# Conditioning-sum path for ten shift/scale pairs: 32-column matmuls, a ScalarE copy and two transposes, with the slot schedule adjusted

A Trainium2 kernel in raw Bass, reviewed for correctness before it was run.

## The reference

~~~python
import jax, jax.numpy as jnp
from jax import lax
import numpy as np
D_MODEL = 2048
BATCH = 1
SEQ = 256
DEPTH = 2
CHUNK = 64
N_EVEN = (DEPTH + 1) // 2
N_ODD = DEPTH // 2
POOL_WIDTH = D_MODEL // 2
POOL_WINDOWS = (2, 4, 8, 16)
POOL_GROUP = POOL_WIDTH // len(POOL_WINDOWS)
GLA_HEADS = 4
GLA_DV = (D_MODEL // 2) // GLA_HEADS
GLA_DK = GLA_DV // 2
GLA_GATE_RANK = 16
GLA_TAU = 16.0
OFF_Q = POOL_WIDTH
OFF_K = OFF_Q + GLA_HEADS * GLA_DK
OFF_V = OFF_K + GLA_HEADS * GLA_DK
OFF_R = OFF_V + GLA_HEADS * GLA_DV
OFF_LR = OFF_R + GLA_HEADS * GLA_DV
P_AB = OFF_LR + GLA_GATE_RANK
MIX_AB = POOL_WIDTH + GLA_HEADS * GLA_DV
ATT_HEADS = 16
ATT_HEAD_DIM = D_MODEL // ATT_HEADS
ATT_PAST_CHUNKS = 8
REL_CLIP = 256
FFN_DIM = 5504
CONV_WIDTH = 3
ALPHA = (2.0 * DEPTH) ** 0.25
BETA = (8.0 * DEPTH) ** -0.25
LN_EPS = 1e-5
kernel_name = "hybrid_pool_gla_chunkattn_deepnorm_adaln"
def layer_norm(x, g, b):
    xf = x.astype(jnp.float32)
    mu = jnp.mean(xf, axis=-1, keepdims=True)
    var = jnp.mean(jnp.square(xf - mu), axis=-1, keepdims=True)
    return ((xf - mu) * lax.rsqrt(var + LN_EPS)).astype(x.dtype) * g + b
def multiscale_pool(u, w_pool, pool_scale):
    S_ = u.shape[1]
    uf = u.astype(jnp.float32)
    cs = jnp.cumsum(uf, axis=1)
    t = jnp.arange(1, S_ + 1, dtype=jnp.float32)
    outs = []
    for gi, w in enumerate(POOL_WINDOWS):
        sl = slice(gi * POOL_GROUP, (gi + 1) * POOL_GROUP)
        cs_g = cs[:, :, sl]
        lagged = jnp.pad(cs_g[:, :S_ - w, :], ((0, 0), (w, 0), (0, 0)))
        count = jnp.minimum(t, float(w))[None, :, None]
        d = (cs_g - lagged) / count - uf[:, :, sl]
        outs.append(jnp.einsum('bsc,cd->bsd', d.astype(u.dtype), w_pool[gi]))
    return jnp.concatenate(outs, axis=-1) * pool_scale
def gla_chunked(q, k, v, log_a):
    B_, S_, H, DK = q.shape
    DV = v.shape[-1]
    nc = S_ // CHUNK
    def blocks(t):
        return t.astype(jnp.float32).reshape(B_, nc, CHUNK, H, t.shape[-1]).transpose(1, 0, 3, 2, 4)
    qb = blocks(q) * (DK ** -0.5)
    kb, vb, gb = blocks(k), blocks(v), blocks(log_a)
    b = jnp.cumsum(gb, axis=3)
    b_last = b[:, :, :, -1:, :]
    q_dec = qb * jnp.exp(b)
    k_inv = kb * jnp.exp(-b)
    k_dec = kb * jnp.exp(b_last - b)
    causal = jnp.tril(jnp.ones((CHUNK, CHUNK), dtype=bool))
    scores = jnp.where(causal, jnp.einsum('nbhid,nbhjd->nbhij', q_dec, k_inv), 0.0)
    o_intra = jnp.einsum('nbhij,nbhjv->nbhiv', scores, vb)
    decay = jnp.exp(b_last)
    def step(state, inp):
        q_n, k_n, v_n, decay_n = inp
        o_inter = jnp.einsum('bhid,bhdv->bhiv', q_n, state)
        state = decay_n[:, :, 0, :, None] * state + jnp.einsum('bhjd,bhjv->bhdv', k_n, v_n)
        return state, o_inter
    state0 = jnp.zeros((B_, H, DK, DV), jnp.float32)
    _, o_inter = lax.scan(step, state0, (q_dec, k_dec, vb, decay))
    o = o_intra + o_inter
    return o.transpose(1, 0, 3, 2, 4).reshape(B_, S_, H, DV)
def even_mixer(u, w_in, w_gate_lr, b_gate, gla_norm_g, w_pool, pool_scale, w_out):
    B_, S_, _ = u.shape
    z = u @ w_in
    q = z[..., OFF_Q:OFF_K].reshape(B_, S_, GLA_HEADS, GLA_DK)
    k = z[..., OFF_K:OFF_V].reshape(B_, S_, GLA_HEADS, GLA_DK)
    v = z[..., OFF_V:OFF_R].reshape(B_, S_, GLA_HEADS, GLA_DV)
    r = z[..., OFF_R:OFF_LR]
    gate_pre = z[..., OFF_LR:] @ w_gate_lr + b_gate
    log_a = (jax.nn.log_sigmoid(gate_pre.astype(jnp.float32)) / GLA_TAU).reshape(B_, S_, GLA_HEADS, GLA_DK)
    o = gla_chunked(q, k, v, log_a)
    mu = jnp.mean(o, axis=-1, keepdims=True)
    var = jnp.mean(jnp.square(o - mu), axis=-1, keepdims=True)
    o = ((o - mu) * lax.rsqrt(var + LN_EPS)).reshape(B_, S_, GLA_HEADS * GLA_DV).astype(u.dtype)
    y_b = jax.nn.silu(r) * (o * gla_norm_g)
    y_a = multiscale_pool(z[..., :POOL_WIDTH], w_pool, pool_scale)
    return jnp.concatenate([y_a, y_b], axis=-1) @ w_out
def chunk_band_attention(q, k, v, rel_bias):
    B_, S_, H, dh = q.shape
    nc = S_ // CHUNK
    pad = ATT_PAST_CHUNKS * CHUNK
    band = pad + CHUNK
    kp = jnp.pad(k, ((0, 0), (pad, 0), (0, 0), (0, 0)))
    vp = jnp.pad(v, ((0, 0), (pad, 0), (0, 0), (0, 0)))
    qi = jnp.arange(CHUNK)[:, None]
    kj = jnp.arange(band)[None, :]
    rel = jnp.clip(pad + qi - kj, -REL_CLIP, REL_CLIP) + REL_CLIP
    bias = rel_bias[:, rel].astype(jnp.float32)
    scale = dh ** -0.5
    def one_chunk(n):
        start = n * CHUNK
        q_n = lax.dynamic_slice_in_dim(q, start, CHUNK, axis=1)
        k_n = lax.dynamic_slice_in_dim(kp, start, band, axis=1)
        v_n = lax.dynamic_slice_in_dim(vp, start, band, axis=1)
        s = jnp.einsum('blhd,bjhd->bhlj', q_n, k_n).astype(jnp.float32) * scale + bias
        s = jnp.where(kj >= pad - start, s, -1e30)
        p = jax.nn.softmax(s, axis=-1).astype(v.dtype)
        return jnp.einsum('bhlj,bjhd->blhd', p, v_n)
    out = lax.map(one_chunk, jnp.arange(nc))
    return out.transpose(1, 0, 2, 3, 4).reshape(B_, S_, H * dh)
def odd_mixer(u, w_qkv, rel_bias, w_o):
    B_, S_, _ = u.shape
    qkv = (u @ w_qkv).reshape(B_, S_, 3, ATT_HEADS, ATT_HEAD_DIM)
    attn = chunk_band_attention(qkv[:, :, 0], qkv[:, :, 1], qkv[:, :, 2], rel_bias)
    return attn @ w_o
def conv_ffn(u, w_up, conv_w, conv_b, w_down):
    S_ = u.shape[1]
    h = u @ w_up
    a, g = h[..., :FFN_DIM], h[..., FFN_DIM:]
    gp = jnp.pad(g, ((0, 0), (CONV_WIDTH - 1, 0), (0, 0)))
    gc = conv_b
    for i in range(CONV_WIDTH):
        gc = gc + gp[:, i:i + S_, :] * conv_w[i]
    return (jax.nn.gelu(gc) * a) @ w_down
def setup_inputs(seed: int = 0) -> dict:
    key = jax.random.key(seed)
    ks = jax.random.split(key, 20)
    D = D_MODEL
    def nrm(k, shape, scale):
        return jax.random.normal(k, shape, jnp.float32) * scale
    return {
        "x": nrm(ks[0], (BATCH, SEQ, D), 1.0),
        "c": nrm(ks[1], (BATCH, D), 1.0),
        "w_ada": nrm(ks[2], (DEPTH, D, 6 * D), 0.2 * D ** -0.5),
        "b_ada": nrm(ks[3], (DEPTH, 6 * D), 0.01),
        "ln_g": 1.0 + nrm(ks[4], (DEPTH, 2, D), 0.02),
        "ln_b": nrm(ks[5], (DEPTH, 2, D), 0.02),
        "w_in_ab": nrm(ks[6], (N_EVEN, D, P_AB), D ** -0.5),
        "w_gate_lr": nrm(ks[7], (N_EVEN, GLA_GATE_RANK, GLA_HEADS * GLA_DK), GLA_GATE_RANK ** -0.5),
        "b_gate": nrm(ks[8], (N_EVEN, GLA_HEADS * GLA_DK), 0.1),
        "gla_norm_g": 1.0 + nrm(ks[9], (N_EVEN, GLA_HEADS * GLA_DV), 0.02),
        "w_pool": nrm(ks[10], (N_EVEN, len(POOL_WINDOWS), POOL_GROUP, POOL_GROUP), POOL_GROUP ** -0.5),
        "pool_scale": 1.0 + nrm(ks[11], (N_EVEN, POOL_WIDTH), 0.02),
        "w_out_ab": nrm(ks[12], (N_EVEN, MIX_AB, D), BETA * MIX_AB ** -0.5),
        "w_qkv": nrm(ks[13], (N_ODD, D, 3 * D), D ** -0.5),
        "rel_bias": nrm(ks[14], (N_ODD, ATT_HEADS, 2 * REL_CLIP + 1), 0.5),
        "w_o": nrm(ks[15], (N_ODD, D, D), BETA * D ** -0.5),
        "w_up": nrm(ks[16], (DEPTH, D, 2 * FFN_DIM), D ** -0.5),
        "conv_w": nrm(ks[17], (DEPTH, CONV_WIDTH, FFN_DIM), CONV_WIDTH ** -0.5),
        "conv_b": nrm(ks[18], (DEPTH, FFN_DIM), 0.02),
        "w_down": nrm(ks[19], (DEPTH, FFN_DIM, D), BETA * FFN_DIM ** -0.5),
    }
def reference(x, c, w_ada, b_ada, ln_g, ln_b, w_in_ab, w_gate_lr, b_gate, gla_norm_g, w_pool,
              pool_scale, w_out_ab, w_qkv, rel_bias, w_o, w_up, conv_w, conv_b, w_down):
    cond = jax.nn.silu(c)
    for l in range(DEPTH):
        mod = (cond @ w_ada[l] + b_ada[l])[:, None, :]
        sh1, sc1, g1, sh2, sc2, g2 = jnp.split(mod, 6, axis=-1)
        u = x * (1.0 + sc1) + sh1
        if l % 2 == 0:
            e = l // 2
            y = even_mixer(u, w_in_ab[e], w_gate_lr[e], b_gate[e], gla_norm_g[e],
                           w_pool[e], pool_scale[e], w_out_ab[e])
        else:
            o = l // 2
            y = odd_mixer(u, w_qkv[o], rel_bias[o], w_o[o])
        x = layer_norm(ALPHA * x + (1.0 + g1) * y, ln_g[l, 0], ln_b[l, 0])
        u = x * (1.0 + sc2) + sh2
        y = conv_ffn(u, w_up[l], conv_w[l], conv_b[l], w_down[l])
        x = layer_norm(ALPHA * x + (1.0 + g2) * y, ln_g[l, 1], ln_b[l, 1])
    return x
_drawn_inputs = setup_inputs
def setup_inputs(seed=0):
    import zlib
    import numpy as np
    out = dict(_drawn_inputs(seed))
    spreads = {}
    factors = {'b_ada': 5.477,
     'w_gate_lr': 3.425,
     'b_gate': 8.0,
     'gla_norm_g': 8.0,
     'pool_scale': 8.0,
     'conv_b': 8.0}
    for name, (base, spread) in spreads.items():
        noise = np.random.default_rng([zlib.crc32(name.encode()), seed]).standard_normal(out[name].shape)
        drawn = base * np.exp(spread * noise) if base else spread * noise
        out[name] = __import__('jax').numpy.asarray(drawn.astype(out[name].dtype))
    for name, factor in factors.items():
        out[name] = (out[name] * factor).astype(out[name].dtype)
    return out
~~~

## The kernel before

This version passed the check below.

Parts that the change does not touch are left out, as marked.

~~~python
import concourse.bass as bass
from concourse import mybir
from contextlib import ExitStack
D = 2048
S = 256
P = 128
F = 5504
KT = D // P
NT = S // P
NCOL = 512
UNIT = 2048
CH = 64
POOL_W = D // 2
WINDOWS = (2, 4, 8, 16)
PG = POOL_W // len(WINDOWS)
GH, GDV, GDK, GRANK, GTAU = 4, 256, 128, 16, 16.0
OFF_Q = POOL_W
OFF_K = OFF_Q + GH * GDK
OFF_V = OFF_K + GH * GDK
OFF_R = OFF_V + GH * GDV
OFF_LR = OFF_R + GH * GDV
AH, AD = 16, 128
REL = 256
DEPTH = 2
ALPHA = (2.0 * DEPTH) ** 0.25
EPS = 1e-5
FT = F // P
FT_A = 20
FT_B = FT - FT_A
NEG = -1e30
RAW_SLOTS, HL_SLOTS, ADA_SLOTS, ADA_FIRST = 4, 2, 4, 8
CONST_COLS = 2 * P
BAND = 3 * P
# ... lines 34 to 50 left out
IN_ORDER = [(Q, 0), (K, 0), (V0, 0), (Q, 1), (K, 1), (V0, 1)]
# ... lines 52 to 54 left out
PART_CHUNKS = [Q, K, V0, V1, R0, R1, P0, P1]
PART_BANKS = {c: 2 * (n % 3) for n, c in enumerate(PART_CHUNKS[:6])} | {P0: 0, P1: 2}
PART_SLOT = {IN_ORDER.index((c, 1)): n for n, c in enumerate(PART_CHUNKS)}
FULL_CHUNKS = [Q, K, R0, R1, P0, P1, V0, V1]
FULL_BANKS = {c: 2 * (n % 2) for n, c in enumerate(FULL_CHUNKS)}
FULL_SLOT = {IN_ORDER.index((c, 3)): n for n, c in enumerate(FULL_CHUNKS)}
IN_UNITS, FRONT_UNITS = 32, 48
OUT_ORDER = [(c, j) for c in (0, 1, 2) for j in (0, 1)] + [(c, j) for c in (0, 1, 2) for j in (2, 3)]
OUT_ORDER += [(3, j) for j in range(4)]
OUT_BANKS = (0, 2, 4, 0)
Y_LAST = {((0, "out"), 3): 1, ((0, "down_b"), 3): 2, ((1, "o"), 3): 3, ((1, "down_b"), 3): 4}
OUT_LAST = {IN_UNITS + OUT_ORDER.index((c, 3)): c for c in range(4)}
LR_SLOT, GATE_SLOT = 17, 19
# ... lines 68 to 70 left out
POOL_MEAN = {26: (0, 1), 28: (2, 3)}
POOL_MAP = {27: (0, 1), 29: (2, 3)}
Y_B_T = {36: (4, 5), 37: (6, 7)}
UP_ORDER = [(0, 0), (1, 0), (0, 1), (1, 1), (2, 0), (2, 1)] + [(c, j) for j in (2, 3) for c in (0, 1, 2)]
UP_BANKS = (2, 0, 6)
UP_END = {UP_ORDER.index((c, 3)): c for c in range(3)}
UP_TOKEN = 3
AFFINE_AT = [(4, 3), (5, 3), (6, 3), (6, 5)]
UP_ROUND = (2, 0, 4)
DOWN_BANKS = {"down_a": (4, 2, 0, 4), "down_b": (2, 0, 4, 2)}
def up_t(layer, name, c):
    n = c - UP_TOKEN if name == "up_a" else c
    at = (FT_A // 2 - UP_TOKEN + FT_B // 2 + 1) * layer + n + (FT_A // 2 - UP_TOKEN if name == "up_b" else 0)
    return n, at, UP_ROUND[2 * n % 3], UP_ROUND[(2 * n + 1) % 3]
QKV_FIRST = [(c, j) for j in range(4) for c in (0, 1)]
QKV_UNITS, ATT_UNITS = 48, 64
QKV_COLS = [4 * s + g for g in range(4) for s in range(3)]
O_ORDER = [(0, 0), (0, 1), (0, 2), (1, 0), (1, 1), (1, 2), (0, 3), (1, 3)] + [(c, j) for c in (2, 3) for j in range(4)]
O_LAST = {c: QKV_UNITS + O_ORDER.index((c, 3)) for c in range(4)}
HEAD_SLOT = [12 * (h // 4) + 8 + (h % 4) * (2 if h < 12 else 1) for h in range(AH)]
SLOT_T = {a: h for h, a in enumerate(HEAD_SLOT)}
SLOT_S = {a + 1: h for h, a in enumerate(HEAD_SLOT)}
SLOT_PT = {a + 3: h for h, a in enumerate(HEAD_SLOT)}
SLOT_PV = {a + 4: h for h, a in enumerate(HEAD_SLOT)}
ADA_PAIRS = [(0, 0, g) for g in range(4)] + [(0, 2, n) for n in range(2)] + [(0, 3, g) for g in range(4)]
ADA_PAIRS += [(0, 5, n) for n in range(2)] + [(1, 0, g) for g in range(4)] + [(1, 3, g) for g in range(2)]
ADA_PAIRS += [(1, 2, n) for n in range(2)] + [(1, 3, g) for g in (2, 3)] + [(1, 5, n) for n in range(2)]
LATE_PAIRS = (8, 9)
UP_PIECES = {0: {1: (2, 3), 5: (4, 5), 8: (6, 7)}, 1: {1: (2, 3), 2: (4, 5), 3: (6, 7)}}
AFTER_UP = {0: 8, 1: 22}
def ada_plan():
    PH = plan()
    at = {}
    def fill(m, first, counts):
        left = [(m + k, r) for k in range(sum(counts) // KT) for r in range(KT)]
        for s, n in enumerate(counts):
            at[first + s] = at.get(first + s, []) + left[:n]
            left = left[n:]
        assert not left
    fill(1, -1, [4] * 4)
    fill(2, 3, [3, 3, 3, 3, 2, 2])
    fill(3, 9, [3, 3, 3, 3, 2, 2])
    fill(4, 15, [2, 2, 3, 2, 2, 3, 2, 2, 3, 2, 2, 3, 2, 2, 2, 1, 1, 1, 1, 2, 4, 4, 3, 3, 1, 3, 1, 3, 1, 1])
    first = PH[0, "up_a"]["unit"]
    fill(8, first - 4, [2, 2, 0, 0, 3, 3, 3, 3])
    fill(9, first + 4, [5, 5, 6])
    for m, layer in ((10, 0), (22, 1)):
        first = PH[layer, "up_a"]["unit"]
        fill(m, first + 16, [1, 2, 1] * 4)
        fill(m + 1, first + 28, [1, 2, 1] * 4)
    first = PH[0, "down_a"]["unit"] + 3
    for m in range(12, 16):
        fill(m, first + KT * (m - 12), [1] * KT)
    fill(16, first + 64, [1, 1, 1, 2, 1, 1, 1, 1, 1, 2, 1, 1, 1, 1])
    fill(17, first + 78, [2, 2, 2, 2, 2, 2, 1, 1, 1, 1])
    first = PH[1, "qkv"]["unit"]
    for n, m in enumerate((18, 19, 20, 21)):
        fill(m, first + (4, 18, 32, 45)[n], [1, 2, 1] * 4)
    ends = {m: max(s for s in at if (m, KT - 1) in at[s]) for m in range(1, len(ADA_PAIRS))}
    sum_at = {m: s + 2 for m, s in ends.items()}
    sum_at |= {m: ends[m] + 1 for m in LATE_PAIRS} | {1: 2, 2: 12, 3: 16, 6: 39}
    sums, number = {}, {(0, 0): 0}
    for m in range(1, len(ADA_PAIRS)):
        for k in range(2 if ADA_PAIRS[m][1] in (2, 5) else 1):
            sums.setdefault(sum_at[m] + k, []).append((m, k))
            number[m, k] = len(number)
    assert [r for s in sorted(at) for r in at[s]] == [(m, r) for m in range(1, len(ADA_PAIRS)) for r in range(KT)]
    return at, sums, number
def build(nc, A, out):
    f32, f32r, i32 = mybir.dt.float32, mybir.dt.float32r, mybir.dt.int32
    ALU = mybir.AluOpType
    ACT = mybir.ActivationFunctionType
    AX = mybir.AxisListType
    PH = plan()
    ctx = ExitStack()
    with ctx:
        used = [2048]
        def region(size):
            at = used[0]
            used[0] += (size + 31) // 32 * 32
            return at
        def place(name, shape, at, dt=f32):
            return nc.alloc_sbuf_tensor_at(name, shape, dt, offset=at)
        raw = place("w_raw", [P, RAW_SLOTS, UNIT], region(RAW_SLOTS * UNIT * 4))
        whi = place("w_hi", [P, HL_SLOTS, UNIT], region(HL_SLOTS * UNIT * 4), f32r)
# ... lines 156 to 217 left out
        C_CONV = 2 * 96
        C_POOL = C_CONV + DEPTH * 4 * FT
        C_NORM = C_POOL + 8
        C_LNG = C_NORM + 8
        C_LNB = C_LNG + 64
# ... lines 223 to 232 left out
        pair = [ctx.enter_context(nc.psum_tensor(f"banks{i}", [P, 2, NCOL], f32)) for i in (0, 2, 4)]
        bank = [pair[i // 2][:, i % 2, :] for i in range(6)]
        bank += [ctx.enter_context(nc.psum_tensor(f"bank{i}", [P, NCOL], f32)) for i in (6, 7)]
        T = bank[4:6]
        ada_p = bank[6]
        def att_o(h):
            return bank[7] if h < 12 else T[0]
        sems = {}
        def sem(name):
            if name not in sems:
                sems[name] = ctx.enter_context(nc.semaphore(name))
            return sems[name]
        w_loaded = [sem(f"w_loaded{i}") for i in range(RAW_SLOTS)]
        w_hi = sem("w_hi_done")
        w_lo = sem("w_lo_done")
        wh_used = sem("w_hi_used")
        w_used = sem("w_used")
        acc_free = sem("acc_free")
        a_loaded = [sem(f"ada_loaded{i}") for i in range(ADA_FIRST)]
        a_step = sem("ada_step")
        a_sum = sem("ada_summed")
        a_out = sem("ada_out")
        A0 = ADA_FIRST
        def ada_slot(m, r):
            if m < 4:
                return r % ADA_FIRST, 2 * m + r // ADA_FIRST + 1
            return r % ADA_SLOTS, 8 + (m - 4) * (KT // ADA_SLOTS) + r // ADA_SLOTS + 1
        def ada_row_at(slot):
            return ada_w[:, slot, :] if slot < ADA_SLOTS else ada_more[:, slot - ADA_SLOTS, :]
        t_full = sem("t_full")
        t_free = sem("t_free")
        u32_done = sem("u32_done")
        u_hi_done = sem("u_hi_done")
        u_ready = sem("u_ready")
        U_FIRST, U_MIX, U_LN, U_ATT = 0, 8, {0: 16, 1: 24, 2: 48}, 32
        T_MIX, T_LN = 0, {0: 8, 1: 16, 2: 24}
        h_T = sem("hid_T")
# ... lines 270 to 273 left out
        a_added = sem("up_a_added")
        h_bias = sem("hid_bias")
        h_tap = sem("hid_tap")
        h_conv = sem("hid_conv")
        h_gelu = sem("hid_gelu")
        h_mul = sem("hid_mul")
        h_hi = sem("hid_hi_done")
        h_lo = sem("hid_lo_done")
        y_half = sem("y_half")
        y_sum = sem("y_sum")
        y_done = sem("y_done")
        H0 = {"up_a": 0, "up_b": FT_A // 2}
        H_LAYER = FT_A // 2 + FT_B // 2 + 1
        Y0 = {(0, "out"): 0, (0, "down_a"): 4, (0, "down_b"): 8, (1, "o"): 12, (1, "down_a"): 16,
              (1, "down_b"): 20}
        ADA_ROWS, ADA_SUMS, SUM_NO = ada_plan()
        ATT_U = PH[1, "qkv"]["unit"]
        def acc_of(m):
            return acc_alt if m in (1, 3, 5, 7, 9) else acc_aux if m in (11, 12, 14, 16, 23) else ada_acc
        def sum_bank(m):
            return T[1] if m in LATE_PAIRS else ada_p
        GATE_NO = {(0, 2): 1, (0, 5): 2, (1, 2): 3, (1, 5): 4}
        ROW_SRC = 15
        def evacuated(key, c):
            layer, name = key
            t = FT_A // 2 - UP_TOKEN + FT_B // 2 + 1
            less = t * layer
            if name in ("down_a", "up_b"):
                less += FT_A // 2 - UP_TOKEN
            if name == "down_b":
                less += t
            return 2 + PH[key]["chunk"] + c - less
        block = ctx.enter_context(nc.Block())
        def unit_no(key, c, j):
            return PH[key]["unit"] + c * PH[key]["n"] + j
        @block.sync
        def _(sp):
            def load_row(m, r):
                layer, part, n = ADA_PAIRS[m]
                slot, _ = ada_slot(m, r)
                sp.wait_ge(a_step, m * KT + r + 1 + (0 if m < 4 else ADA_FIRST - ADA_SLOTS))
                w = A["w_ada"][layer].rearrange("(k p) (s n c) -> p k s n c", p=P, s=6, n=4)
                w = w[:, r, part, 2 * n:2 * n + 2, :] if part in (2, 5) else w[:, r, part:part + 2, n, :]
# ... lines 317 to 391 left out
            for v in range(FRONT_UNITS):
# ... lines 393 to 407 left out
                if v == 20:
                    sp.wait_ge(a_step, A0 + 4 * KT)
                    sp.dma_start(sums_in[:, :], A["sums"]).then_inc(sem("pool_in"), 16)
                    sp.dma_start(band[:, :, :], A["band"]).then_inc(sem("pool_in"), 16)
                    for g in range(4):
# ... lines 413 to 416 left out
            mlp(0, 4)
            sp.wait_ge(a_sum, SUM_NO[16, 0] + 1)
            ln_load(1)
            w_q = A["w_qkv"][0].rearrange("(k p) (c n) -> p k c n", p=P, n=NCOL)
            w_o = A["w_o"][0].rearrange("(k p) (c n) -> p k c n", p=P, n=NCOL)
            for v in range(ATT_UNITS):
                if v < QKV_UNITS:
                    c, j = QKV_FIRST[v] if v < 8 else (v // 4, v % 4)
                    load_quarter(ATT_U + v, w_q, QKV_COLS[c], j)
                else:
                    load_quarter(ATT_U + v, w_o, *O_ORDER[v - QKV_UNITS])
                if v == 7:
                    sp.wait_ge(sem("ln_affine"), 8)
                    rb = A["rel_bias"]
                    sp.dma_start(toep[:, :, :], bass.AP(rb.tensor, REL - 127, [[1, P], [2 * REL + 1, AH], [1, S]])
                                 ).then_inc(sem("toep_in"), 16)
                    gate_load(1, 2, 12)
                if v == 56:
                    sp.wait_ge(sem("att_max"), AH)
                    ln_load(2)
            mlp(1, 16)
            ln_load(3)
            out_v = out[0].rearrange("(t p) n -> p t n", p=P)
            for n in range(4):
                sp.wait_ge(sem("ln_affine"), 13 + n)
                sp.dma_start(out_v[:, :, n * NCOL:(n + 1) * NCOL], x[:, :, n * NCOL:(n + 1) * NCOL]
                             ).then_inc(sem("out_done"), 16)
            sp.wait_ge(sem("out_done"), 4 * 16)
        @block.scalar
        def _(act):
            def hi_unit(u, width=UNIT):
                act.wait_ge(w_loaded[u % RAW_SLOTS], 32 * (u // RAW_SLOTS + 1))
                if u >= HL_SLOTS:
                    act.wait_ge(wh_used, u - 1)
                    act.wait_ge(w_lo, u + (RAW_SLOTS - 1))
                nc.scalar.activation(whi[:, u % HL_SLOTS, 0:width], raw[:, u % RAW_SLOTS, 0:width], ACT.Copy
                                     ).then_inc(w_hi, 1)
            def steps(key, lo, hi, mid=None, more=True):
                ph = PH[key]
                for c in range(lo, hi):
                    own = 2 if key[1] == "up_b" and c == 11 else ph["n"]
                    for j in range(2, own + 2):
                        if j >= own and not more and c == hi - 1:
                            continue
                        if key[1] in ("up_a", "up_b") and j == own + 1:
                            g_lower(*key, c)
                        hi_unit(unit_no(key, c, j), ph["kts"][j] * NCOL if j < own else UNIT)
                        if j == 2 and mid:
                            mid(c)
                    if key[1] in ("up_a", "up_b"):
                        a_lower(*key, c)
            def g_lower(layer, name, c):
                n, at, b, _ = up_t(layer, name, c)
                nf = 1 if name == "up_b" and c == 11 else 2
                act.wait_ge(g_full, at + 1)
                nc.scalar.activation(g_sum[:, 0:nf, :], pair[b // 2][:, 0:nf, S:2 * S], ACT.Copy).then_inc(g_low, 1)
            def a_lower(layer, name, c):
                n, at, _, b = up_t(layer, name, c)
                nf = 1 if name == "up_b" and c == 11 else 2
                act.wait_ge(w_used, unit_no((layer, name), c, 2 if nf == 1 else 4))
                nc.scalar.activation(a_sum_t[:, 0:nf, :], pair[b // 2][:, 0:nf, S:2 * S], ACT.Copy).then_inc(a_low, 1)
            def hid_out(key):
                def tail(c):
                    b = UP_BANKS[c]
                    act.wait_ge(w_used, PH[key]["unit"] + UP_ORDER.index((c, 3)) + 1)
                    for t in range(NT):
                        ins = nc.scalar.activation(g_tok[:, t, :], bank[b + t][:, :], ACT.Copy)
                    ins.then_inc(acc_free, 1)
                return tail
            act.dma_start(rows[0:96, 0:DEPTH, :], A["b_ada"].rearrange("l (r c) -> r l c", c=P)
                          ).then_inc(sem("b_ada_in"), 16)
            act.wait_ge(sem("c_T"), 1)
            nc.scalar.activation(silu_c[:, :], bank[2][:, 0:KT], ACT.Silu).then_inc(sem("silu_c"), 1)
            def x_piece(v):
                act.wait_ge(sem("xT_full"), v + 1)
                nc.scalar.activation(xT[:, 2 * v:2 * v + 2, :], bank[7].rearrange("p (k s) -> p k s", k=2), ACT.Copy
                                     ).then_inc(sem("xT_out"), 1)
            def u_piece(v):
                act.wait_ge(a_out, 2 + SUM_NO[v // 2, 0])
                act.wait_ge(sem("xT_out"), v + 1)
                for k in range(2):
                    kt = 2 * v + k
                    ins = nc.scalar.activation(uhi[:, kt, :], xT[:, kt, :], ACT.Identity,
                                               scale=mod[:, kt + KT:kt + KT + 1], bias=mod[:, kt:kt + 1])
                ins.then_inc(u_hi_done, 1)
            def mix_piece(v, src, col):
                act.wait_ge(t_full, T_MIX + v + 1)
                act.wait_ge(u_ready, U_MIX + v + 1)
                for k in range(2):
                    ins = nc.scalar.activation(u32[:, v % 2, k * S:(k + 1) * S], src[:, k * S:(k + 1) * S],
                                               ACT.Identity, scale=cols[:, col + k:col + k + 1])
                ins.then_inc(t_free, 1)
                act.wait_ge(t_free, 2 + T_MIX + v + 1)
                nc.scalar.activation(uhi[:, 2 * v:2 * v + 2, :], u32[:, v % 2, :].rearrange("p (k s) -> p k s", k=2),
                                     ACT.Copy).then_inc(u_hi_done, 1)
            for v in range(2):
                x_piece(v)
            hi_unit(0)
            hi_unit(1)
            for v in range(2):
                u_piece(v)
            for s in range(FRONT_UNITS):
                if s == 2:
                    for v in (2, 3):
                        x_piece(v)
                    for v in (2, 3):
                        u_piece(v)
                hi_unit(s + 2)
                if s in PART_SLOT:
                    n = PART_SLOT[s]
                    c = PART_CHUNKS[n]
                    act.wait_ge(w_used, s + 1)
                    for t in range(NT):
                        ins = nc.scalar.activation(z[:, t, c * NCOL:(c + 1) * NCOL], bank[PART_BANKS[c] + t][:, :],
                                                   ACT.Copy)
                    ins.then_inc(sem("z_part"), 1)
                if s in (7, 10):
                    for v in (4, 5) if s == 7 else (6, 7):
# ... lines 535 to 538 left out
                if s == 11:
                    act.wait_ge(sem("lr_in"), 16)
                    nc.scalar.activation(w_lrh[:, :, :], w_lr[:, :, :], ACT.Copy).then_inc(sem("lr_hi"), 1)
                if s == LR_SLOT + 1:
                    act.wait_ge(sem("lr_one"), 1)
                    act.wait_ge(sem("lr"), 1)
                    nc.scalar.activation(lrT[0:GRANK, :], bank[7][0:GRANK, 0:S], ACT.Copy).then_inc(sem("lr_out"), 1)
                if s == GATE_SLOT:
                    act.wait_ge(sem("gate_pre"), 1)
# ... lines 548 to 550 left out
                    act.wait_ge(sem("ls"), 1)
                    nc.scalar.activation(kdec[:, :, :], kdec[:, :, :], ACT.Exp, scale=-1.0).then_inc(sem("ls"), 1)
                    act.wait_ge(sem("ls"), 2)
                    nc.scalar.activation(kdec[:, :, :], kdec[:, :, :], ACT.Ln, bias=1.0).then_inc(sem("ls"), 1)
# ... lines 555 to 601 left out
            def ln_park(s, v):
                act.wait_ge(t_full, T_LN[s] + v + 1)
                nc.scalar.activation(xn_T[:, 2 * v - 8:2 * v - 6, :], T[v % 2].rearrange("p (k s) -> p k s", k=2),
                                     ACT.Copy).then_inc(t_free, 1)
            def ln_late_piece(s, v):
                act.wait_ge(sem("ln_quarter"), s + v // 2 - 1)
# ... lines 608 to 640 left out
            def hidden(layer, name, c, nf=2):
# ... lines 642 to 657 left out
                act.wait_ge(h_mul, q + 2)
                nc.scalar.activation(hhi[:, 2 * c:2 * c + nf, :], h32[:, 0:nf, :], ACT.Copy).then_inc(h_hi, 1)
            def mlp(layer):
                for name in ("up_a", "up_b"):
                    key = (layer, name)
                    last = PH[key]["chunks"] - 1
                    prev = lambda c: hidden(layer, name, c - 1)
                    if name == "up_a":
                        up_first(layer)
                        for j in range(2, 6):
                            hi_unit(unit_no(key, 3, j))
                            if j == 2:
                                hidden(layer, name, 1)
# ... lines 671 to 675 left out
                        a_lower(layer, name, 3)
                    else:
                        steps(key, 0, 1)
                    steps(key, 1 if name == "up_b" else 4, 11 if name == "up_b" else last + 1, mid=prev)
                    if name == "up_b":
                        hidden(layer, name, last - 1)
                        steps(key, last, last + 1)
                    hidden(layer, name, last, 1 if name == "up_b" else 2)
                    steps((layer, "down" + name[2:]), 0, 4, more=not (layer == DEPTH - 1 and name == "up_b"))
            ln_sd(0)
            mlp(0)
            ln_sd(1)
            ln_piece(1, 0)
            ln_piece(1, 1)
            for u in range(ATT_UNITS):
                hi_unit(ATT_U + u + 2)
                if u < 3:
                    ln_piece(1, 2 * u + 2)
                    ln_piece(1, 2 * u + 3)
                if u in (6, 7) or 8 <= u < QKV_UNITS and u % 4 == 3:
                    c = u - 6 if u < 8 else u // 4
                    at = QKV_COLS[c] * NCOL
                    act.wait_ge(w_used, ATT_U + u + 1)
                    for t in range(NT):
                        ins = nc.scalar.activation(qkv[:, t, at:at + NCOL], bank[2 * (c % 2) + t][:, :], ACT.Copy)
                    ins.then_inc(acc_free, 1)
                if u in SLOT_T:
                    h = SLOT_T[u]
                    act.wait_ge(sem("att_T"), h + 1)
                    nc.scalar.activation(qkT[:, h % 2, 0:S], T[0][:, 0:S], ACT.Copy, scale=float(AD) ** -0.5)
                    nc.scalar.activation(qkT[:, h % 2, S:2 * S], T[0][:, S:2 * S], ACT.Copy
                                         ).then_inc(sem("att_qk"), 1)
                if u in SLOT_S:
# ... lines 709 to 734 left out
        def _(dve):
# ... lines 736 to 746 left out
            def ada_row(m, r):
                slot, loads = ada_slot(m, r)
                acc, w = acc_of(m), ada_row_at(slot)
                dve.wait_ge(a_loaded[slot], 16 * loads)
                if r == 0:
                    nc.vector.tensor_scalar(acc[:, :], w, silu_c[:, 0:1], None, ALU.mult).then_inc(a_step, 1)
                else:
                    dve.wait_ge(a_step, m * KT + A0 + r)
                    nc.vector.scalar_tensor_tensor(acc[:, :], w, silu_c[:, r:r + 1], acc[:, :],
                                                   ALU.mult, ALU.add).then_inc(a_step, 1)
            def ada_evac(m, k):
                layer, part, n = ADA_PAIRS[m]
                dve.wait_ge(a_sum, SUM_NO[m, k] + 1)
                if part in (2, 5):
                    dve.wait_ge(sem("gate_in"), 16 * GATE_NO[layer, part])
                    to = gate[:, (2 * n + k) * NCOL:(2 * n + k + 1) * NCOL]
                    nc.vector.scalar_tensor_tensor(to, ada_p[:, :], 1.0, to, ALU.add, ALU.add).then_inc(a_out, 1)
                else:
                    at = 96 * layer + KT * part + 4 * n
                    p = sum_bank(m)
                    nc.vector.tensor_tensor(mod[:, at:at + 4], p[:, 0:4], cols[:, at:at + 4], ALU.add)
                    at += KT
                    nc.vector.scalar_tensor_tensor(mod[:, at:at + 4], p[:, 4:8], 1.0, cols[:, at:at + 4],
                                                   ALU.add, ALU.add).then_inc(a_out, 1)
                    if part == 3 and n >= 2:
                        dve.wait_ge(a_out, SUM_NO[m, k] + 2)
                        ln_quarters(2 * layer, n, n + 1).then_inc(sem("ln_quarter"), 1)
            def ln_quarters(s, first, last):
                at, ks = (48, 96, 144)[s], slice(4 * first, 4 * last)
                shift, scale = (mod[:, at + KT * i + 4 * first:at + KT * i + 4 * last] for i in range(2))
                g, b = (cols[:, c + s * KT + 4 * first:c + s * KT + 4 * last] for c in (C_LNG, C_LNB))
                nc.vector.tensor_tensor(ln_cols[:, 0, ks], g, scale, ALU.mult)
                link(nc.vector.tensor_tensor(ln_cols[:, 1, ks], b, scale, ALU.mult))
                return nc.vector.tensor_tensor(ln_cols[:, 1, ks], ln_cols[:, 1, ks], shift, ALU.add)
            def u_first(m):
                dve.wait_ge(a_out, 2 + SUM_NO[m, 0])
                dve.wait_ge(sem("xT_out"), 2 * m + 2)
                for v in (2 * m, 2 * m + 1):
                    for k in range(2):
                        kt = 2 * v + k
                        ins = nc.vector.tensor_scalar(u32[:, v % 2, k * S:(k + 1) * S], xT[:, kt, :],
                                                      mod[:, kt + KT:kt + KT + 1], mod[:, kt:kt + 1], ALU.mult, ALU.add)
                link(ins)
                for v in (2 * m, 2 * m + 1):
                    u_lo(U_FIRST + v, slice(2 * v, 2 * v + 2), v % 2)
            def beside(s):
                for m, k in ADA_SUMS.get(s, ()):
                    ada_evac(m, k)
                for m, r in ADA_ROWS.get(s, ()):
                    ada_row(m, r)
            def steps(key, lo, hi, mid=None, tail=None, more=True, hold=False):
                ph = PH[key]
                for c in range(lo, hi):
# ... lines 800 to 816 left out
            def y_out(key, first, stats, banks=(0, 2, 0, 2), ends=None):
                ph = PH[key]
                def tail(c):
                    y = Y0[key] + c
                    cs = slice(c * NCOL, (c + 1) * NCOL)
                    if (key, c) in Y_LAST:
# ... lines 823 to 826 left out
                        nc.vector.bn_stats(bn[:, 0, c, :], x[:, 0, cs])
                        dve.wait_ge(w_used, ends[c] + 1 if ends else unit_no(key, c, ph["n"]))
                        nc.vector.tensor_tensor(y_tmp[:, 1, :], bank[banks[c] + 1][:, :], gate[:, cs], ALU.mult
                                                ).then_inc(acc_free, 1)
                        dve.wait_ge(acc_free, evacuated(key, c) + 1)
                        nc.vector.scalar_tensor_tensor(x[:, 1, cs], x[:, 1, cs], ALPHA if first else 1.0,
                                                       y_tmp[:, 1, :], ALU.mult, ALU.add).then_inc(y_sum, 1)
                        dve.wait_ge(y_sum, y + 1)
                        nc.vector.bn_stats(bn[:, 1, c, :], x[:, 1, cs]).then_inc(y_done, 1)
                        return
                    dve.wait_ge(w_used, ends[c] + 1 if ends else unit_no(key, c, ph["n"]))
                    for t in range(NT):
                        ins = nc.vector.tensor_tensor(y_tmp[:, t, :], bank[banks[c] + t][:, :], gate[:, cs], ALU.mult)
# ... lines 840 to 860 left out
            def layer_norm(s, last, after=None):
# ... lines 862 to 864 left out
                link(ins)
                nc.vector.tensor_scalar(var, mv[:, :, 1], EPS, None, ALU.add).then_inc(sem("ln_var"), 1)
                if not last:
                    ln_quarters(s, 0, 4 if s == 1 else 2)
# ... lines 869 to 977 left out
            nc.vector.memset(t1[:, 0:1], 0.0).then_inc(w_lo, RAW_SLOTS)
            nc.vector.memset(t1[:, 1:2], 0.0).then_inc(a_step, A0)
            nc.vector.memset(var[:, 0:1], 0.0).then_inc(a_out, 1)
            nc.vector.memset(var[:, 1:2], 0.0).then_inc(u_ready, 2)
            nc.vector.memset(sd[:, 0:1], 0.0).then_inc(t_free, 2)
# ... lines 983 to 987 left out
            dve.wait_ge(sem("rows_T"), 1)
            nc.vector.tensor_copy(cols[:, 0:C_CONV], bank[0][:, 0:C_CONV]).then_inc(sem("cols_in"), 1)
            dve.wait_ge(sem("cols_in"), 1)
            ada_evac(0, 0)
# ... lines 992 to 1027 left out
            for s in range(FRONT_UNITS):
# ... lines 1029 to 1047 left out
                if s in FULL_SLOT:
# ... lines 1049 to 1051 left out
                    dve.wait_ge(w_used, s + 1)
                    dve.wait_ge(sem("z_part"), PART_CHUNKS.index(c) + 1)
                    for t in range(NT):
                        ins = nc.vector.tensor_tensor(z[:, t, cs], z[:, t, cs], bank[FULL_BANKS[c] + t][:, :], ALU.add)
# ... lines 1056 to 1091 left out
                if s == 34:
                    dve.wait_ge(sem("gla_n"), GH)
                    nc.vector.tensor_scalar(gvar, gmv[:, :, 1], EPS, None, ALU.add).then_inc(sem("gla_var"), 1)
                beside(s)
                if s == 34:
# ... lines 1097 to 1159 left out
        def _(pe):
# ... lines 1161 to 1204 left out
                            pe.wait_ge(h_lo, late[1])
                        for t in range(NT):
                            product(h_at, whi, n, t, start=first and n == 0)
                            ins = product(l_at, whi, n, t)
                ins.then_inc(wh_used, 1)
                pe.wait_ge(w_lo, u + (RAW_SLOTS + 1))
                for n in range(count):
                    for t in range(NT):
                        ins = product(h_at, wlo, n, t, stop=last and n == count - 1)
                ins.then_inc(w_used, 1)
            def ada_sum(m, k):
                acc = acc_of(m)
                pe.wait_ge(a_step, m * KT + (A0 + KT))
                pe.wait_ge(a_out, SUM_NO[m, k] + 1)
                p = sum_bank(m)
                if ADA_PAIRS[m][1] in (2, 5):
                    ins = nc.tensor.matmul(ada_p[:, :], ones, acc[:, k * NCOL:(k + 1) * NCOL], start=True, stop=True)
                else:
                    for q in range(8):
                        ins = nc.tensor.matmul(p[:, q:q + 1], acc[:, q * P:(q + 1) * P], ones[:, 0:1],
                                               start=True, stop=True)
                ins.then_inc(a_sum, 1)
            def beside(s):
                for m, k in ADA_SUMS.get(s, ()):
                    ada_sum(m, k)
            def down(key, late):
                ph = PH[key]
                start = [sum(ph["kts"][:j]) for j in range(ph["n"])]
                layer = key[0]
                up = "up" + key[1][4:]
                last = PH[layer, up]["chunks"] - 1
                for c in range(4):
                    b = DOWN_BANKS[key[1]][c]
                    if c == 0:
                        pe.wait_ge(a_added, up_t(layer, up, last - 1)[1] + 1)
                    if c == 1:
                        pe.wait_ge(g_added, up_t(layer, up, last)[1] + 1)
                    if c == 2:
                        pe.wait_ge(a_added, up_t(layer, up, last)[1] + 1)
                    if c == 3:
                        pe.wait_ge(acc_free, evacuated(key, 0) + 1)
                    for j in range(ph["n"]):
                        unit(unit_no(key, c, j), [(k, start[j] + k) for k in range(ph["kts"][j])], (hhi, hlo),
                             j == 0, j == ph["n"] - 1, bank[b:b + 2], None, late,
                             by_tile=Y_LAST.get((key, c)) if j == ph["n"] - 1 else None)
                        beside(unit_no(key, c, j))
            def unit_T(u, kts, nf, banks, first, last, second):
                pe.wait_ge(w_hi, u + 1)
                slot, width = u % HL_SLOTS, nf * P
                tile = lambda w, k, s, i: w[:, slot, (2 * k + 1 - s) * width + i * P:(2 * k + 1 - s) * width + (i + 1) * P]
                def hi_part(s):
                    for i in range(nf):
# ... lines 1257 to 1311 left out
            def up_first(layer):
# ... lines 1313 to 1315 left out
                for e, (c, j) in enumerate(UP_ORDER):
# ... lines 1317 to 1319 left out
                    if c == 2 and j == 0:
                        pe.wait_ge(a_out, SUM_NO[AFTER_UP[layer], 0] + 1)
                    unit(u, [(k, 4 * j + k) for k in range(4)], (uhi, ulo), j == 0, j == 3,
                         bank[UP_BANKS[c]:UP_BANKS[c] + 2], piece=U_LN[s] + 2 * j)
# ... lines 1324 to 1327 left out
                    if e == 10:
                        if not layer:
                            pe.wait_ge(a_out, SUM_NO[LATE_PAIRS[1], 0] + 2)
                        hidden_T(layer, "up_a", 0)
                    beside(u)
# ... lines 1333 to 1445 left out
            for u in range(FRONT_UNITS):
                if u < IN_UNITS:
# ... lines 1448 to 1450 left out
                    if j == 0 and PART_CHUNKS.index(c) >= 3:
                        pe.wait_ge(sem("z_part"), PART_CHUNKS.index(c) - 2)
                    if j == 2:
                        n = FULL_CHUNKS.index(c)
# ... lines 1455 to 1504 left out
                for v in Y_B_T.get(u, ()):
                    pe.wait_ge(sem("y_b"), v - 3)
                    if v == 5:
                        pe.wait_ge(a_out, 1 + SUM_NO[5, 1] + 1)
                    channels_T(lambda t, k: z[:, t, OFF_Q + (k - 8) * P:OFF_Q + (k - 7) * P], bank[7 - v % 2], T_MIX, v)
                if u == 39:
# ... lines 1511 to 1534 left out
            def att_values(h):
# ... lines 1536 to 1543 left out
                nc.tensor.matmul(to[:, P:S], qkv[:, 1, v0:v0 + AD], probT[:, h % 2, 2 * P:3 * P],
                                 start=False, stop=True).then_inc(sem("att_o"), 1)
            def att_heads_T(h):
                pe.wait_ge(acc_free, evacuated((1, "qkv"), 3 * (h // 4)) + 2)
# ... lines 1548 to 1580 left out
_INS = ["x", "c", "w_ada", "b_ada", "ln_g", "ln_b", "w_in_ab", "w_gate_lr", "b_gate", "gla_norm_g", "w_pool",
# ... lines 1582 to 1599 left out
def kernel(**inputs):
# ... lines 1601 to 1605 left out
    for name, a in [(n, inputs[n]) for n in _INS] + list(constant_tables().items()):
        a = np.ascontiguousarray(a)
        arrays[f"in_{name}"] = a
        args[name] = nc.dram_tensor(f"in_{name}", a.shape, mybir.dt.from_np(a.dtype), kind="ExternalInput").ap()
    out = nc.dram_tensor("out_x", (1, S, D), mybir.dt.float32, kind="ExternalOutput").ap()
# ... lines 1611 to 1614 left out
~~~

## The change

For ten shift/scale pairs the partition sum of the adaLN accumulator no longer uses eight matmuls that each load 128 columns of the accumulator as weights. Four matmuls with a 32-column block of ones sum 256 accumulator columns each into one quadrant of `ada_p`. ScalarE then copies that block back into the first 256 accumulator columns, and two PE transposes put the sums on partitions for VectorE to read with a stride of 32. The fold runs one slot before the sum, and most of the folded sums move one slot later to make room.

~~~diff
--- before.py
+++ after.py
@@ -95,8 +95,9 @@
 ADA_PAIRS = [(0, 0, g) for g in range(4)] + [(0, 2, n) for n in range(2)] + [(0, 3, g) for g in range(4)]
 ADA_PAIRS += [(0, 5, n) for n in range(2)] + [(1, 0, g) for g in range(4)] + [(1, 3, g) for g in range(2)]
 ADA_PAIRS += [(1, 2, n) for n in range(2)] + [(1, 3, g) for g in (2, 3)] + [(1, 5, n) for n in range(2)]
 LATE_PAIRS = (8, 9)
+FOLDED = (2, 6, 12, 13, 14, 15, 16, 17, 20, 21)
 UP_PIECES = {0: {1: (2, 3), 5: (4, 5), 8: (6, 7)}, 1: {1: (2, 3), 2: (4, 5), 3: (6, 7)}}
 AFTER_UP = {0: 8, 1: 22}
 def ada_plan():
     PH = plan()
@@ -121,22 +122,24 @@
     first = PH[0, "down_a"]["unit"] + 3
     for m in range(12, 16):
         fill(m, first + KT * (m - 12), [1] * KT)
     fill(16, first + 64, [1, 1, 1, 2, 1, 1, 1, 1, 1, 2, 1, 1, 1, 1])
-    fill(17, first + 78, [2, 2, 2, 2, 2, 2, 1, 1, 1, 1])
+    fill(17, first + 78, [2] * 8)
     first = PH[1, "qkv"]["unit"]
     for n, m in enumerate((18, 19, 20, 21)):
         fill(m, first + (4, 18, 32, 45)[n], [1, 2, 1] * 4)
     ends = {m: max(s for s in at if (m, KT - 1) in at[s]) for m in range(1, len(ADA_PAIRS))}
     sum_at = {m: s + 2 for m, s in ends.items()}
     sum_at |= {m: ends[m] + 1 for m in LATE_PAIRS} | {1: 2, 2: 12, 3: 16, 6: 39}
+    sum_at |= {m: sum_at[m] + 1 for m in FOLDED if m > 6}
+    folds = {sum_at[m] - 1: m for m in FOLDED}
     sums, number = {}, {(0, 0): 0}
     for m in range(1, len(ADA_PAIRS)):
         for k in range(2 if ADA_PAIRS[m][1] in (2, 5) else 1):
             sums.setdefault(sum_at[m] + k, []).append((m, k))
             number[m, k] = len(number)
     assert [r for s in sorted(at) for r in at[s]] == [(m, r) for m in range(1, len(ADA_PAIRS)) for r in range(KT)]
-    return at, sums, number
+    return at, sums, number, folds
 def build(nc, A, out):
     f32, f32r, i32 = mybir.dt.float32, mybir.dt.float32r, mybir.dt.int32
     ALU = mybir.AluOpType
     ACT = mybir.ActivationFunctionType
@@ -250,8 +253,10 @@
         acc_free = sem("acc_free")
         a_loaded = [sem(f"ada_loaded{i}") for i in range(ADA_FIRST)]
         a_step = sem("ada_step")
         a_sum = sem("ada_summed")
+        a_fold = sem("ada_folded")
+        a_fold_out = sem("ada_fold_out")
         a_out = sem("ada_out")
         A0 = ADA_FIRST
         def ada_slot(m, r):
             if m < 4:
@@ -285,9 +290,9 @@
         H0 = {"up_a": 0, "up_b": FT_A // 2}
         H_LAYER = FT_A // 2 + FT_B // 2 + 1
         Y0 = {(0, "out"): 0, (0, "down_a"): 4, (0, "down_b"): 8, (1, "o"): 12, (1, "down_a"): 16,
               (1, "down_b"): 20}
-        ADA_ROWS, ADA_SUMS, SUM_NO = ada_plan()
+        ADA_ROWS, ADA_SUMS, SUM_NO, ADA_FOLDS = ada_plan()
         ATT_U = PH[1, "qkv"]["unit"]
         def acc_of(m):
             return acc_alt if m in (1, 3, 5, 7, 9) else acc_aux if m in (11, 12, 14, 16, 23) else ada_acc
         def sum_bank(m):
@@ -443,8 +448,13 @@
                              ).then_inc(sem("out_done"), 16)
             sp.wait_ge(sem("out_done"), 4 * 16)
         @block.scalar
         def _(act):
+            def fold_out(s):
+                if s in ADA_FOLDS:
+                    m = ADA_FOLDS[s]
+                    act.wait_ge(a_fold, FOLDED.index(m) + 1)
+                    nc.scalar.activation(acc_of(m)[:, 0:2 * P], ada_p[:, 0:2 * P], ACT.Copy).then_inc(a_fold_out, 1)
             def hi_unit(u, width=UNIT):
                 act.wait_ge(w_loaded[u % RAW_SLOTS], 32 * (u // RAW_SLOTS + 1))
                 if u >= HL_SLOTS:
                     act.wait_ge(wh_used, u - 1)
@@ -455,8 +465,9 @@
                 ph = PH[key]
                 for c in range(lo, hi):
                     own = 2 if key[1] == "up_b" and c == 11 else ph["n"]
                     for j in range(2, own + 2):
+                        fold_out(unit_no(key, c, j - 2) - 1)
                         if j >= own and not more and c == hi - 1:
                             continue
                         if key[1] in ("up_a", "up_b") and j == own + 1:
                             g_lower(*key, c)
@@ -515,8 +526,9 @@
             hi_unit(1)
             for v in range(2):
                 u_piece(v)
             for s in range(FRONT_UNITS):
+                fold_out(s - 1)
                 if s == 2:
                     for v in (2, 3):
                         x_piece(v)
                     for v in (2, 3):
@@ -687,8 +699,9 @@
             ln_sd(1)
             ln_piece(1, 0)
             ln_piece(1, 1)
             for u in range(ATT_UNITS):
+                fold_out(ATT_U + u - 1)
                 hi_unit(ATT_U + u + 2)
                 if u < 3:
                     ln_piece(1, 2 * u + 2)
                     ln_piece(1, 2 * u + 3)
@@ -763,11 +776,17 @@
                     nc.vector.scalar_tensor_tensor(to, ada_p[:, :], 1.0, to, ALU.add, ALU.add).then_inc(a_out, 1)
                 else:
                     at = 96 * layer + KT * part + 4 * n
                     p = sum_bank(m)
-                    nc.vector.tensor_tensor(mod[:, at:at + 4], p[:, 0:4], cols[:, at:at + 4], ALU.add)
+                    shift, scale = p[:, 0:4], p[:, 4:8]
+                    four = lambda tile, a: tile[:, a:a + 4]
+                    if m in FOLDED:
+                        p = p[:, 0:2 * P].rearrange("p (k q r) -> p q k r", k=2, q=4)[:, :, :, 0]
+                        shift, scale = p[:, 0:2, :], p[:, 2:4, :]
+                        four = lambda tile, a: tile[:, a:a + 4].rearrange("p (q k) -> p q k", q=2)
+                    nc.vector.tensor_tensor(four(mod, at), shift, four(cols, at), ALU.add)
                     at += KT
-                    nc.vector.scalar_tensor_tensor(mod[:, at:at + 4], p[:, 4:8], 1.0, cols[:, at:at + 4],
+                    nc.vector.scalar_tensor_tensor(four(mod, at), scale, 1.0, four(cols, at),
                                                    ALU.add, ALU.add).then_inc(a_out, 1)
                     if part == 3 and n >= 2:
                         dve.wait_ge(a_out, SUM_NO[m, k] + 2)
                         ln_quarters(2 * layer, n, n + 1).then_inc(sem("ln_quarter"), 1)
@@ -1216,16 +1235,30 @@
                 acc = acc_of(m)
                 pe.wait_ge(a_step, m * KT + (A0 + KT))
                 pe.wait_ge(a_out, SUM_NO[m, k] + 1)
                 p = sum_bank(m)
-                if ADA_PAIRS[m][1] in (2, 5):
+                if m in FOLDED:
+                    pe.wait_ge(a_fold_out, FOLDED.index(m) + 1)
+                    for n in range(2):
+                        ins = nc.tensor.transpose(p[:, n * P:(n + 1) * P], acc[:, n * P:(n + 1) * P], ident)
+                elif ADA_PAIRS[m][1] in (2, 5):
                     ins = nc.tensor.matmul(ada_p[:, :], ones, acc[:, k * NCOL:(k + 1) * NCOL], start=True, stop=True)
                 else:
                     for q in range(8):
                         ins = nc.tensor.matmul(p[:, q:q + 1], acc[:, q * P:(q + 1) * P], ones[:, 0:1],
                                                start=True, stop=True)
                 ins.then_inc(a_sum, 1)
+            def ada_fold(m):
+                acc = acc_of(m)
+                pe.wait_ge(a_step, m * KT + (A0 + KT))
+                pe.wait_ge(a_out, SUM_NO[m, 0] + 1)
+                for q in range(4):
+                    ins = nc.tensor.matmul(ada_p[32 * q:32 * q + 32, 0:2 * P], ones[:, 0:32],
+                                           acc[:, 2 * P * q:2 * P * (q + 1)], start=True, stop=True)
+                ins.then_inc(a_fold, 1)
             def beside(s):
+                if s in ADA_FOLDS:
+                    ada_fold(ADA_FOLDS[s])
                 for m, k in ADA_SUMS.get(s, ()):
                     ada_sum(m, k)
             def down(key, late):
                 ph = PH[key]
~~~

## The check

The check is the build for the chip, then a run in the instruction-level simulator with its race detector on. The run must end, and the outputs must be finite and agree with the reference within bounds. The ways it can end:

A. it passes
B. a data race: two accesses to the same memory (SBUF, PSUM or DRAM) that nothing orders, a PSUM bank conflict among them
C. a semaphore race: a wait that different increments can meet, or an increment or clear that is not ordered with a wait and can change what the wait sees
D. deadlock or hang: instructions wait on each other for ever, whether the build finds the cycle, the simulator stops, or the run times out
E. NaN or inf turns up in an output or on the way
F. wrong values: finite, but they differ from the reference by more than the check allows
G. a read of memory that was never written or still holds another tile's data, or an access out of bounds
H. the build refuses the kernel: no space, an operand or instruction that the hardware rules do not allow, or a check of the builder such as low-precision accumulation
I. the chip stops the program with an error

## The review, before the run

**Layout: safe.** Fold matmul q leaves `sum[256q + c]` on partitions 32q..32q+31. Transpose n puts `sum[256q + 128n + c']` at column `128n + 32q + j`. The view `"p (k q r) -> p q k r"` at r = 0 yields old column 2q+k. So q = 0,1 is shift and q = 2,3 is scale, and `four` orders `mod` and `cols` the same way.

**PE operands: probably legal.** Outputs start at partitions 0/32/64/96 with 32 columns. The Trainium skill's TensorE page lists those column tiles. Each `start=True` clears its own quadrant only.

**Handshake: safe in itself.** `a_fold`, `a_fold_out` and `a_sum` each rise once per folded pair, in `FOLDED` order. ScalarE reads `ada_p` after `a_fold`, and the transposes overwrite it after `a_fold_out`. Both PE steps wait for earlier evacuations through `a_out`. Every fold slot seems to have a matching ScalarE call: `steps` covers up_b and the down phases, and the front and attention loops use `s - 1`.

**Accumulator reuse: the place that deserves least trust.** `ada_row(m, 0)` overwrites the whole accumulator and waits only for its load. Nothing in it waits for PE. The protection is program order: `ada_evac` of the previous owner, which waits for `a_sum`, must come earlier on VectorE.
- 12 to 16 alternate `acc_aux` and `ada_acc`, with many slots of room.
- 17 to 18: `[2] * 8` ends 17 earlier. By inferred unit counts its sum falls before qkv slot 1, and 18 starts at slot 4. Safe.
- 20 to 21: both use `ada_acc`. Pair 20 fills qkv slots 32..43, so its sum was at 45. Pair 21 starts at 45, and `beside` evacuates before it runs rows, so the old code was exactly tight.
- Now `sum_at |= {m: sum_at[m] + 1 for m in FOLDED if m > 6}` moves pair 20's sum to 46 and its fold to 45. The starts `(4, 18, 32, 45)` did not move.

In slot 45 VectorE therefore runs `ada_row(21, 0)` with no evacuation of pair 20 before it. It writes `ada_acc[:, :]` while PE's `ada_fold(20)` reads it. ScalarE then writes columns 0:256, and the transposes read them in slot 46.

No semaphore shown restores the order. The fold waits for `a_step >= 20*16 + 24 = 344`, which stays true after row (21,0) makes it 345. The load of that row waits for 341, reached before pair 20 is complete. VectorE's evacuation of pair 20 first appears in slot 46, after the write. The weight pipeline holds engines only to within about two slots.

If an attention semaphore did order everything, pair 20 would sum wrong data, or ScalarE would overwrite 256 columns of pair 21's first row.

**Bank 6 in the front phase: also doubtful.** `channels_T(..., bank[7 - v % 2], ...)` at slot 37 puts v = 7 in bank 6, which is `ada_p`. Pair 6's sum was pinned at 39. There unit (0,3) uses K tiles 12..15, so it presumably waits for mix pieces 6 and 7 first. The fold now writes bank 6 at slot 38, after unit (0,2), which uses pieces 4 and 5 only. `ada_fold` waits for `a_step` and `a_out`, not `t_free`. Unless a hidden line waits, this races with the ScalarE read of piece 7. The Trainium skill's PSUM page makes overlapping accesses to one bank and quadrant an error.

**Deadlock.** For pair 2, the ScalarE copy runs at the start of slot 12. That appears to precede the `u_piece` calls that need the pair. Folds at chunk starts in up_b put a ScalarE step after `hidden`; this looks acyclic, but those lines are hidden.

**Numerics.** The path stays fp32, and the transposes add nothing.

Chances: A 5%, B 80%, C 1%, D 5%, E 1%, F 5%, G 1%, H 2%, I 0%.

Forecast: B.

## The result

The version failed with a data race.

~~~text
PsumBankConflict: PSUM bank conflict (core 0): PE WRITE(bank6) and the earlier Activation READ(bank6) both use PSUM bank 6, partitions 0-31, and nothing orders them: the earlier instruction is Activation instruction #138 and engine PE is only synchronized with Activation instructions through #133. Two engines may not access one 2048-byte PSUM bank within the same 32-partition quadrant at the same time, reads included and whether or not their bytes overlap (here partitions 0-127 on Activation and 0-31 on PE): the bank is one single-ported RAM per partition and the hardware does not arbitrate. On trn2 the NEFF runs to completion and NRT reports TRAINIUM_NC_ERROR_TYPE_PSUM_COLLISION (NRT_EXEC_COMPLETED_WITH_ERR, code 1004), a colliding read can return corrupted data and a colliding Activation or DVE write is mostly dropped; measured for every pairing of a PE write, an Activation read or write and a DVE read or write in one block, clean across quadrants and across banks. Order the two with a semaphore wait, or put them on different banks. (neuron-cc's scheduler fences such pairs, in a pass concourse does not run; Tile serializes the accesses to each PSUM bank.)
Prior Instruction I-2391 : ACT Activation wait:S[u_ready]>=16 out=[dt.float32@u_f32_92_set+512:[[1024, 128], [1, 256]]] in=[dt.float32@bank6_set:[[512, 128], [1, 256]], 0, dt.float32@cols_58_set+550:[[680, 128], [1, 1]], 0] func=ActivationFunctionType.Identity 
Current Instruction I-10124 :  PE Matmult wait:S[ada_out]>=9 out=[dt.float32@bank6_set:[[512, 32], [1, 256]]] in=[dt.float32@ada_acc_53_set:[[1024, 128], [1, 256]], dt.float32@consts_57_set+128:[[256, 128], [1, 32]]] start_tensor_calc=True stop_tensor_calc=True tile_size=(128, 32) tile_position=(0, 0) 
~~~

## The repair

A later version passed the same check. Against the failing version:

~~~diff
--- before.py
+++ after.py
@@ -90,19 +90,19 @@
 HEAD_SLOT = [12 * (h // 4) + 8 + (h % 4) * (2 if h < 12 else 1) for h in range(AH)]
 SLOT_T = {a: h for h, a in enumerate(HEAD_SLOT)}
 SLOT_S = {a + 1: h for h, a in enumerate(HEAD_SLOT)}
 SLOT_PT = {a + 3: h for h, a in enumerate(HEAD_SLOT)}
 SLOT_PV = {a + 4: h for h, a in enumerate(HEAD_SLOT)}
 ADA_PAIRS = [(0, 0, g) for g in range(4)] + [(0, 2, n) for n in range(2)] + [(0, 3, g) for g in range(4)]
 ADA_PAIRS += [(0, 5, n) for n in range(2)] + [(1, 0, g) for g in range(4)] + [(1, 3, g) for g in range(2)]
 ADA_PAIRS += [(1, 2, n) for n in range(2)] + [(1, 3, g) for g in (2, 3)] + [(1, 5, n) for n in range(2)]
 LATE_PAIRS = (8, 9)
-FOLDED = (2, 6, 12, 13, 14, 15, 16, 17, 20, 21)
+FOLDED = (2, 12, 13, 14, 15, 16, 17, 20, 21)
 UP_PIECES = {0: {1: (2, 3), 5: (4, 5), 8: (6, 7)}, 1: {1: (2, 3), 2: (4, 5), 3: (6, 7)}}
 AFTER_UP = {0: 8, 1: 22}
 def ada_plan():
     PH = plan()
     at = {}
     def fill(m, first, counts):
         left = [(m + k, r) for k in range(sum(counts) // KT) for r in range(KT)]
         for s, n in enumerate(counts):
             at[first + s] = at.get(first + s, []) + left[:n]
@@ -120,19 +120,19 @@
         fill(m, first + 16, [1, 2, 1] * 4)
         fill(m + 1, first + 28, [1, 2, 1] * 4)
     first = PH[0, "down_a"]["unit"] + 3
     for m in range(12, 16):
         fill(m, first + KT * (m - 12), [1] * KT)
     fill(16, first + 64, [1, 1, 1, 2, 1, 1, 1, 1, 1, 2, 1, 1, 1, 1])
     fill(17, first + 78, [2] * 8)
     first = PH[1, "qkv"]["unit"]
     for n, m in enumerate((18, 19, 20, 21)):
-        fill(m, first + (4, 18, 32, 45)[n], [1, 2, 1] * 4)
+        fill(m, first + (4, 18, 32, 47)[n], [1, 2, 1] * 4)
     ends = {m: max(s for s in at if (m, KT - 1) in at[s]) for m in range(1, len(ADA_PAIRS))}
     sum_at = {m: s + 2 for m, s in ends.items()}
     sum_at |= {m: ends[m] + 1 for m in LATE_PAIRS} | {1: 2, 2: 12, 3: 16, 6: 39}
     sum_at |= {m: sum_at[m] + 1 for m in FOLDED if m > 6}
     folds = {sum_at[m] - 1: m for m in FOLDED}
     sums, number = {}, {(0, 0): 0}
     for m in range(1, len(ADA_PAIRS)):
         for k in range(2 if ADA_PAIRS[m][1] in (2, 5) else 1):
             sums.setdefault(sum_at[m] + k, []).append((m, k))
~~~

## Which parts matter

Each of these was run through the same check:

- only the part of the repair at lines 99 to 99 (from `FOLDED = (2, 6, 12, 13, 14, 15, 16, 17, 20, 21)`) of the failing version: failed with a data race ("RaceCondition: Single-core race (core 0) / WRITE(ada_acc_53) without proper synchronization with prior op READ(ada_acc_53) which is PE instruction #6502, but this WRITE is only synchronized with PE instructions through #6501. / Prior Instruction I-16195 :  PE Matmult wait:S[ada_out]>=27 out=[dt.float32@bank6_set:[[512, 32], [1, 256]]] in=[dt.float32@ada_acc_53_set:[[1024, 128], [1, 256]], dt.float32@consts_57_set+128:[[256, 128], [1, 32]]] start_tensor_calc=True stop_tensor_calc=True tile_size=(128, 32) tile_position=(0, 0) ")
- only the part of the repair at lines 129 to 129 (from `fill(m, first + (4, 18, 32, 45)[n], [1, 2, 1] * 4)`) of the failing version: failed with a data race, as before

## Why

Bank 6 has at least two users in the front phase. It is `ada_p`, and through `bank[7 - v % 2]` it also holds the odd transposed pieces that `Y_B_T` lists. The change gave it a PE write one slot earlier than before.

**The first failure.** `Y_B_T = {36: (4, 5), 37: (6, 7)}` puts piece 7 into bank 6 on PE in slot 37. ScalarE then reads it in `mix_piece`. The prior instruction in the message is that read: `u_ready >= 16` is `U_MIX + v + 1` with v = 7. The scale at column 550 is `C_NORM` (544) plus 6.

The current instruction waits for `ada_out >= 9`, which is `SUM_NO + 1` with sum number 8, that is pair 6. Its 32-partition output at partition 0 is the q = 0 matmul of `ada_fold(6)`.

Pair 6's sum is pinned by `6: 39`. The rule `folds = {sum_at[m] - 1: m for m in FOLDED}` therefore puts its fold in slot 38.

`OUT_ORDER` makes slot 38 unit (0, 2) and slot 39 unit (0, 3). Their K tiles are 8 to 11 and 12 to 15, so pieces 6 and 7 are first consumed in slot 39. That fits the old sum being safe at 39. The consuming waits are in lines left out, so this is inferred from the passing versions.

The fold's own waits do not reach piece 7:
- `a_step >= 120` counts VectorE row steps.
- `a_out >= 9` was already met in slot 36, where PE waits for `1 + SUM_NO[5, 1] + 1`, also 9, before transposing piece 5.

PE is known to follow ScalarE only through instruction #133, and the read is #138.

**The second fault.** Adding 1 to the sum slot of the later folded pairs moves pair 20's sum from qkv slot 45 to 46 and its fold to 45. Pair 21 still starts at 45 in the same `ada_acc`. `ada_row(21, 0)` has no wait for PE, and VectorE's evacuation of pair 20 now comes in slot 46, after that write.

**What the runs of parts decide.** With line 99 alone, the bank conflict is gone and a race on `ada_acc` appears. Its PE read waits for `ada_out >= 27`, which is sum number 26, pair 20. The message does not print the writing instruction; `ada_row(21, 0)` is the write that fits. With line 129 alone, the check still fails with a data race as before. Both lines are needed, and they are independent.

**Why they cure it.** Without 6 in `FOLDED`, the adaLN sum path makes no PE write to bank 6 in slot 38. Pair 6 is summed at 39 by the eight matmuls, as in the version that passed. The `a_fold` and `a_fold_out` counts stay consistent because every wait on them goes through `FOLDED.index`.

Starting pair 21 at 47 puts VectorE's evacuation of pair 20, in slot 46, before the first overwrite in program order. That evacuation waits for `a_sum`, which follows fold, copy and transposes. Neither line merely silences the check.

By the order inside VectorE's `beside`, a start at 46 should suffice too (not run). Folding pair 6 at 39 with its sum at 40 might also work (not run). The evidence does not say why 47 was chosen.

## On a chip

It could fail there too, though no chip run is shown. The Trainium skill's PSUM page says two engines on one bank and quadrant at once raise `PSUM_COLLISION` (status 1004) and that colliding reads return wrong data; from the code, a fold that runs wholly ahead of the ScalarE read would also replace part of piece 7 with sums. The `ada_acc` race could likewise let pair 21's first row enter pair 20's sums, which rests on the code alone.

## The review in hindsight

The letter was right, and both real faults were found. The step "`ada_fold` waits for `a_step` and `a_out`, not `t_free`" describes the reported conflict exactly, with slot 38, unit (0, 2) and piece 7 worked out.

The ranking differed from what the tool reported first. The review called the pair 20 to 21 reuse of `ada_acc` the place that deserves least trust and left bank 6 conditional with "Unless a hidden line waits". The tool stopped at bank 6, which comes earlier in the program. The accumulator race showed up only once line 99 was repaired.

One printed line could have firmed up the bank 6 suspicion. For v = 5 PE already waits for `1 + SUM_NO[5, 1] + 1` = 9 in slot 36, the same value as the fold's own `a_out` wait. That wait therefore adds no order after slot 36. Whether the left-out lines add a wait could not be read.

The accumulator arithmetic (rows in 32 to 43, sum moved to 46, fold at 45, pair 21 at 45, 344 against 341) agrees with the run of line 99 alone.

## What to carry to other kernels

When a step is split into an early and a late half, treat the early half as a new access. For its slot, list every other user of the bank and of the operand, and check which wait orders each one. A wait that an earlier instruction of the same engine has already met, with no decrement or clear of the semaphore in between, adds no order. When a consumer moves later in a static schedule, recheck the first overwrite of its buffer, above all where the old spacing was exactly enough.
